# A change to a kernel

A Trainium2 kernel in raw Bass. Each change is traced through the code before it is run; then its result is given, and at the end why.

## The inputs

From the reference program:

~~~python
D_MODEL = 1024
BATCH = 1
SEQ = 256
DEPTH = 2
N_MIXERS = 4
D_FF = 2816
MEM_LEN = 256
X_HEADS = 4
X_HEAD_DIM = 128
X_WIDTH = X_HEADS * X_HEAD_DIM
POOL_WINDOWS = (2, 4, 8, 16)
POOL_GROUPS = len(POOL_WINDOWS)
POOL_GROUP_DIM = D_MODEL // POOL_GROUPS
DIFF_HEAD_DIM = 64
DIFF_HEADS = D_MODEL // (2 * DIFF_HEAD_DIM)
DIFF_QK = DIFF_HEADS * 2 * DIFF_HEAD_DIM
DIFF_V = DIFF_HEADS * 2 * DIFF_HEAD_DIM
Q_BLOCK = 128
MLSTM_HEADS = 4
MLSTM_HEAD_DIM = D_MODEL // MLSTM_HEADS
MLSTM_CONV = 4
MLSTM_CHUNK = 64
GLA_HEADS = 4
GLA_KEY_DIM = D_MODEL // 2 // GLA_HEADS
GLA_VALUE_DIM = D_MODEL // GLA_HEADS
GLA_GATE_RANK = 16
GLA_TAU = 16.0
GLA_CHUNK = 64
NORM_EPS = 1e-6
SUBLN_EPS = 1e-5
POOL_IN = D_MODEL + X_WIDTH
DIFF_IN = 2 * DIFF_QK + DIFF_V + X_WIDTH
MLSTM_IN = 4 * D_MODEL + 2 * MLSTM_HEADS + X_WIDTH
GLA_IN = 2 * GLA_HEADS * GLA_KEY_DIM + 2 * D_MODEL + GLA_GATE_RANK + X_WIDTH
MIX_OUT = D_MODEL + X_WIDTH
DEPTH_2 = 1
N_MEM = 256
NEG_INF = -1e30
def setup_inputs(seed=0):
    out = dict(first_inputs(seed))
    for name, value in second_inputs(seed + 1).items():
        if name != "x":
            out[name + "_2"] = value
    return out
def setup_inputs(seed=0):
    import zlib
    import numpy as np
    out = dict(_drawn_inputs(seed))
    spreads = {}
    factors = {'mem_norm_g': 5.274, 'diff_norm_g': 3.784}
    for name, (base, spread) in spreads.items():
        noise = np.random.default_rng([zlib.crc32(name.encode()), seed]).standard_normal(out[name].shape)
        drawn = base * np.exp(spread * noise) if base else spread * noise
        out[name] = __import__('jax').numpy.asarray(drawn.astype(out[name].dtype))
    for name, factor in factors.items():
        out[name] = (out[name] * factor).astype(out[name].dtype)
    return out
~~~

## The kernel

This version passes the check below. Parts that the changes do not touch are left out, as marked.

~~~python
import math
from contextlib import ExitStack
import numpy as np
import concourse.bass as bass
from concourse import mybir
F32 = mybir.dt.float32
F32R = mybir.dt.float32r
ALU = mybir.AluOpType
ACT = mybir.ActivationFunctionType
AX = mybir.AxisListType
P = 128
D = 1024
S = 256
KT = D // P
D_FF = 2816
MID_TILES = D_FF // P
CHUNK = 2048
POOL_WINDOWS = (2, 4, 8, 16)
RAW = 3
RING = 3
COLS = CHUNK // KT
PAIRS = MID_TILES // 2
MEM_TILE = 0
LAM_INIT = 0.8 - 0.6 * math.exp(-0.3 * 1)
HEADS = 8
# ... lines 26 to 42 left out
def tables():
# ... lines 44 to 76 left out
        lg = np.log(1.0 - 2.0 ** (-5.0 - h))
        d = np.arange(S)[None, :] - p[:, None]
        d = np.where(d >= 0, np.exp(lg * np.maximum(d, 0)), 0.0) * 64 ** -0.5
        decay += [d, d[:, 0:P]]
# ... lines 81 to 89 stand in the diff
        self.chunks = []
        self.bank_reader = []
        self.c = self.e = self.read = self.m = self.y = self.j = self.u = self.aux = 0
        self.acts = 0
# ... lines 94 to 101 left out
        self.acc_taken = None
        self.y_copied = 0
        self.draining = False
        self.acc_j = 0
        self.late_steps = set()
# ... lines 107 to 110 left out
        self.moves, self.move_behind = {}, {}
    def add(self, kind, **k):
        k["kind"] = kind
        self.items.append(k)
        return k
    def chunk(self, kind, source, amid=None, **k):
        self.chunks.append(source)
        item = dict(k, kind=kind, c=self.c, opened=amid is not None)
        if amid:
            self.add("open", chunk=item)
            amid()
        self.items.append(item)
        self.c += 1
        return item
# ... lines 125 to 140 left out
    def prep(self, gain, resid, last_down=None, double=False, wait=False):
        it = self.add("prep", gain=gain, resid=resid, first=self.acts, acts_free=self.acts_users,
                      x_new=self.x_new, y=self.y, y_chunk=self.y_chunk, x_turned=self.x_turned, n=self.stat,
                      double=double, wait=wait)
# ... lines 145 to 149 left out
        self.acc_taken = ("acts_lo", self.acts)
# ... lines 151 to 156 left out
    def mem_prep(self, gain, kts, tiles, source):
        self.add("mem_prep", gain=gain, kts=kts, tiles=tiles, source=source, first=self.mem,
                 users=self.c if source == "mem2" else 0)
        self.mem += len(kts)
    def post_norm(self, gain):
        self.add("post_sums", gain=gain, y=self.y, y_chunk=self.y_chunk, n=self.stat, y_copied=self.y_copied)
        self.y_copied += 4
        self.acc_taken = ("y_copied", self.y_copied)
        self.statistic("y", "y")
    def down(self, source_name, idx, pairs, mid=None):
        for n, (pair, tiles) in enumerate(pairs):
            if n:
                yield
            last = n == len(pairs) - 1
            self.last_down = self.chunk(
                "down", (source_name, idx, "rows", pair), None if last else mid, tiles=tiles, first=(n == 0),
                last=last, mixed=max(self.tile_at[t] for t in tiles), j=self.acc_j, acc_taken=self.acc_taken,
# ... lines 174 to 186 stand in the diff
        self.used("x")
        for t in range(2):
            self.bank_reader.append(("mid_done", 2 * (self.m + p) + t + 1))
# ... lines 190 to 192 left out
    def to_read(self, n):
        for _ in range(n):
            self.read += 1
            self.bank_reader.append(("prod_read", self.read))
# ... lines 197 to 219 stand in the diff
        self.y_chunk = self.c
    def project(self, source, col, dest, at, of="x", mid=None, factors=None):
        self.chunk("cols", (*source, "cols", col), mid, dest=dest, at=at, of=of, e=self.e, factors=factors,
# ... lines 223 to 225 left out
    def project_tokens(self, source, col, dest, at, of="x", mid=None, between=None):
        for k_half in range(2):
            self.chunk("rows_half", (*source, "half", (k_half, col)), mid, e=self.e, k_half=k_half, dest=dest, at=at,
                       of=of, acts=self.acts if of == "x" else self.mem, free=self.bank_free(2))
            self.used(of)
            if between and k_half == 0:
# ... lines 232 to 238 left out
    def ticks(self, groups):
        todo = [[(unit, comp) for unit in group for comp in range(unit["comps"])] for group in groups]
        first, first_u, rest = self.j, self.u, 0
        slot_free, shown = set(), set()
# ... lines 243 to 334 left out
def mem_units(heads, dims, q, layer=0):
    tiles = dims // P
# ... lines 337 to 342 left out
        self.pl, self.units, self.which = pl, units, which
# ... lines 344 to 387 left out
    def downs(slot, name, idx, pairs, between=None):
# ... lines 389 to 392 left out
    tiles = [MEM_TILE + kt for kt in range(KT)]
# ... lines 394 to 410 left out
    slot = slots(ticks)
# ... lines 412 to 434 left out
    down = pl.down("pool_w_out", 0, pairs_of(4, 5, 0, 1, 2, 3))
# ... lines 436 to 455 left out
    slot = slots(ticks, norms)
    def query(pair, mid=slot):
        pl.project(w, pair * COLS, "q", 2 * pair, mid=mid,
                   factors=[2.0 ** (h + 1) * 64 ** -0.5 for h in (2 * pair, 2 * pair + 1)])
    def key(pair, mid=slot):
# ... lines 461 to 508 left out
    slot = slots(ticks, norms)
    def roped_slot(dest, at, which, read, units=()):
# ... lines 511 to 558 left out
    slot = slots(ticks)
# ... lines 560 to 583 left out
    name, idx, how, at = source
    w = inputs[name][idx]
    if how == "gate_up":
        pair, k_half = at
# ... lines 588 to 590 left out
        k_half, col = at
# ... lines 592 to 598 left out
        out.reshape(4, 32, 2, D)[...] = v
    elif how == "rows":
        v = w[2 * P * at:2 * P * (at + 1)].reshape(2, P, D).transpose(1, 0, 2)
        out.reshape(P, 2, D)[...] = v
    else:
        out.reshape(P, 8, COLS)[...] = w.reshape(8, P, COLS).transpose(1, 0, 2)
def build(nc, A, plan):
    items = plan.items
    N = plan.c
    assert len(plan.chunks) == N
    with ExitStack() as ctx:
        def sb(name, shape, dt=F32):
            return ctx.enter_context(nc.sbuf_tensor(name, shape, dt))
        def sem(name):
            return ctx.enter_context(nc.semaphore(name))
        raw = sb("raw", [P, RAW, CHUNK])
# ... lines 615 to 619 left out
        mix_h = sb("mix_h", [P, 12, S], F32R)
        mix_l = sb("mix_l", [P, 12, S], F32R)
# ... lines 622 to 682 left out
        acc_bank = [ctx.enter_context(nc.psum_tensor(f"acc{b}", [P, 512], F32)) for b in range(4)]
        prod_bank = [ctx.enter_context(nc.psum_tensor(f"prod{b}", [P, 512], F32)) for b in range(2)]
        aux = ctx.enter_context(nc.psum_tensor("aux", [P, 512], F32))
        o_bank = ctx.enter_context(nc.psum_tensor("o_bank", [P, 2, S], F32))
        acc = [b[:] for b in acc_bank]
# ... lines 688 to 690 left out
        raw_loaded = [sem(f"raw_loaded{n}") for n in range(RAW)]
# ... lines 692 to 699 left out
        late_tabs_loaded = sem("late_tabs_loaded")
# ... lines 701 to 705 left out
        lo_done = sem("lo_done")
        chunk_used = sem("chunk_used")
# ... lines 708 to 713 left out
        early_blocks_moved = sem("early_blocks_moved")
        late_blocks_moved = sem("late_blocks_moved")
        mid_hi = sem("mid_hi")
        mid_lo = sem("mid_lo")
# ... lines 718 to 752 left out
        by_name = {"acts_lo": acts_lo, "y_copied": y_copied, "exp_done": exp_done, "decayed": decayed,
                   "max_done": max_done, "hn_scaled": hn_scaled, "roped": roped, "mixed": mixed, "gated": gated,
                   "turned_read": turned_read, "rb_done": rb_done, "mid_lo": mid_lo, "aux_done": aux_done,
                   "prod_read": prod_read, "mid_done": mid_done, "turned": turned, "o_done": o_done}
        def score_at(j):
            if j in plan.late_steps:
                return prod_flat[0]
            return score[j % 2]
        def turned_at(unit):
            return aux[:] if unit["late"] else acc[2]
        def output_at(unit):
            if unit["out_tiles"] == 2 or unit["half"] == 0:
                return o_bank[:].rearrange("p a b -> p (a b)")
            return prod_flat[1] if unit["late_v"] else acc[3]
        def group_bank(it, g):
            return (prod[it["e"] % 2], prod[(it["e"] + 1) % 2], aux[:].rearrange("p (a b) -> p a b", a=2), o_bank)[g]
        def reader(engine, told):
            if told:
                engine.wait_ge(by_name[told[0]], told[1])
# ... lines 772 to 777 stand in the diff
            return slice(k * 512, (k + 1) * 512)
        def tokens(t):
            return slice(t * P, (t + 1) * P)
# ... lines 781 to 791 left out
        def _(sp):
            weights = A["weights"]
            sp.dma_start(vecs[:], A["vecs"]).then_inc(vecs_loaded, 16)
            for c in range(2):
                for k in range(4):
                    if k % 2 == 0:
                        kt = 4 * c + k
                        sp.dma_start(q_t[:, kt:kt + 2], A["x_t"][:, kt:kt + 2]).then_inc(xt_loaded[kt // 2], 16)
                    sp.dma_start(raw[:, c, quarter(k)], weights[c][:, quarter(k)]).then_inc(piece_loaded[c][k], 16)
            for k in range(4):
# ... lines 802 to 810 stand in the diff
                    sp.wait_ge(mid_lo, m)
                    move_blocks(sp, (0, 1), early_blocks_moved)
            first = items[-1]["x_new"]
            for b in range(4):
                t, cols = piece(b)
                sp.wait_ge(x_new, first + b + 1)
                sp.dma_start(A["out"][:, t, cols], x[:, t, cols]).then_inc(stored, 16)
            sp.wait_ge(stored, 64)
        @block.gpsimd
        def _(pool):
            pool.memset(mem_v[:, 0, 0:512], 0.0).then_inc(ready, 1)
            state = {"own": 0}
            def own(ins):
                ins.then_inc(pool_step, 1)
                state["own"] += 1
                pool.wait_ge(pool_step, state["own"])
            def statistic(it):
# ... lines 828 to 830 left out
                else:
                    pool.wait_ge(squared, plan.squares[n])
# ... lines 833 to 844 left out
            for it in items:
                kind = it["kind"]
                if kind == "stat":
# ... lines 848 to 853 left out
                    if it["n"] == 0:
                        pool.wait_ge(chunk_used, 1)
                        pool.dma_start(tabs[:, FIRST_TABLES:], A["tabs"][:, FIRST_TABLES:]).then_inc(late_tabs_loaded, 16)
# ... lines 857 to 860 left out
                elif kind == "up" and it["k_half"] and it["m"] in plan.moves:
                    pool.wait_ge(blocks_turned, plan.moves[it["m"]])
                    pool.wait_ge(mid_lo, it["m"])
# ... lines 864 to 882 left out
        def _(pe):
# ... lines 884 to 895 left out
            def token_passes(out, slot, a, still_hi, still_lo, first, last):
                wh, wl = w_hi[:, slot, a:a + 512], w_lo[:, slot, a:a + 512]
                pe.matmul(out, still_hi, wh, start=first, stop=False, skip_group_check=True)
                pe.matmul(out, still_hi, wl, start=False, stop=False, skip_group_check=True)
                return pe.matmul(out, still_lo, wh, start=False, stop=last, skip_group_check=True)
# ... lines 901 to 904 left out
            def turn_half(it, h):
                pe.wait_ge(x_new, it["x_new"] + 2 * h + 2)
                for j in range(2):
                    bank = acc[2 * h + j]
                    for i in range(2):
                        kt = 4 * h + 2 * j + i
                        for t in range(2):
                            mm = pe.transpose(bank[:, i * S + t * P:i * S + (t + 1) * P],
                                              x[:, t, kt * P:(kt + 1) * P], ident)
                    mm.then_inc(x_turned, 1)
# ... lines 915 to 917 left out
            def turn_mid(it):
                pe.wait_ge(mid_done, 2 * it["m"] + 2)
                reader(pe, it["aux_reader"])
                for n in range(2):
                    for t in range(2):
                        mm = pe.transpose(aux[:, n * S + t * P:n * S + (t + 1) * P],
                                          mid_tok[it["m"] % 2][:, t, tokens(n)], ident)
                mm.then_inc(aux_done, 1)
            def columns_chunk(it, parts):
# ... lines 927 to 930 left out
                for kt in [kt for part in parts for kt in range(4 * part, 4 * part + 4)]:
                    if seen[it["of"]] < it["acts"]:
                        pe.wait_ge(lo_done_of, it["acts"] if it["of"] == "mem2" else it["acts"] - KT + kt + 1)
                    for half in range(2):
                        mm = column_passes(bank[:, half], slot, kt * COLS + half * P, hi[:, base + kt],
# ... lines 936 to 938 left out
                if 1 in parts:
                    seen[it["of"]] = it["acts"]
                    mm.then_inc(chunk_used, 1)
            def tokens_chunk(it, parts):
                of = it["of"]
                lo_done_of, hi, lo, base = operand(of)
                slot, k_half = it["c"] % RING, it["k_half"]
                for t in parts:
                    if k_half == 0 and it["c"] != 2:
                        reader(pe, it["free"][t])
                    for k in range(4):
                        kt = 4 * k_half + k
# ... lines 951 to 954 left out
                        mm = token_passes(up_bank(it, t), slot, k * 512, hi[:, base + kt, tokens(t)],
                                          lo[:, base + kt, tokens(t)], kt == 0, kt == KT - 1)
                    if t == 0:
                        if k_half:
                            mm.then_inc(half_done, 1)
                        turn_pending()
                if 1 in parts:
# ... lines 962 to 985 stand in the diff
                reader(pe, it["acc_taken"])
                for j in (it["j"] - 2, it["j"] - 1):
                    reader(pe, plan.score_reader.get(j))
# ... lines 989 to 992 left out
            def group_chunk(it):
                pe.wait_ge(acts_lo, it["acts"])
                for g in range(4):
# ... lines 996 to 999 left out
                    for half in range(2):
                        for n in range(2):
                            mm = column_passes(group_bank(it, g)[:, half], it["c"] % RING,
                                               (2 * g + n) * COLS + half * P, acts_h[:, 2 * g + n],
                                               acts_l[:, 2 * g + n], n == 0, n == 1)
                    mm.then_inc(group_done if g < 3 else chunk_used, 1)
                seen["x"] = it["acts"]
            def chunk(it, parts):
                if 0 in parts:
                    if it["c"] >= RAW:
                        pe.wait_ge(lo_done, it["c"] + 1)
                    for told in it["late_readers"]:
                        reader(pe, told)
                    if it["kind"] == "down":
                        if "mid" in it:
                            pe.wait_ge(mid_lo, it["mid"] + 1)
                        else:
                            pe.wait_ge(mixed, it["mixed"])
                        if it["first"]:
                            free_accumulators(it)
                if it["kind"] == "cols":
                    columns_chunk(it, parts)
                elif it["kind"] == "group":
                    group_chunk(it)
                elif it["kind"] == "down":
                    down_chunk(it, parts)
                else:
                    tokens_chunk(it, parts)
            def scores(it):
# ... lines 1029 to 1039 left out
                for t in range(2):
                    for unit, comp, j in it["S"]:
# ... lines 1042 to 1045 left out
                        if unit["table"] == "decay":
                            at, width = ((0, 256), (256, 128))[t]
                            mm = pe.matmul(bank[:, at:at + width], dests[k][r0:r1, kt, t * P:(t + 1) * P],
                                           dests[q][r0:r1, qt, S - width:S], start=True, stop=True)
                        else:
                            at, width = unit["shape"][t]
                            for n in range(unit["tiles"]):
                                mm = pe.matmul(bank[:, at:at + width], dests[q][r0:r1, qt + n, t * P:(t + 1) * P],
                                               dests[k][r0:r1, kt + n, 0:width], start=(n == 0),
                                               stop=(n == unit["tiles"] - 1))
                        if t == 1:
                            mm.then_inc(score_done, 1)
            def turn_weights(it):
# ... lines 1059 to 1068 left out
                for m in range(2):
                    for t, (at, width) in enumerate(unit["shape"]):
                        if m * P < width:
                            mm = pe.transpose(bank[:, out:out + P], p_slots[j % 3][:, at + m * P:at + (m + 1) * P],
                                              ident)
                            out += P
                mm.then_inc(turned, 1)
            def outputs(it):
# ... lines 1077 to 1098 left out
                for n in range(unit["out_tiles"]):
                    for t in range(2):
                        for unit, j in it["V"]:
# ... lines 1102 to 1109 left out
                            mm = pe.matmul(out[:, to], vt[:, 1, c:c + w], src[:, late], start=False, stop=True,
                                           skip_group_check=True)
                            if n == unit["out_tiles"] - 1:
                                mm.then_inc(o_done, 1)
# ... lines 1114 to 1120 left out
            def first_chunk(it):
                for k in range(4):
                    pe.wait_ge(acts_lo, k + 1)
                    piece_ready(0, k)
                    for t in range(2):
                        mm = token_passes(prod_flat[t], 0, k * 512, acts_h[:, k, tokens(t)], acts_l[:, k, tokens(t)],
                                          k == 0, False)
                mm.then_inc(chunk_used, 1)
# ... lines 1129 to 1135 stand in the diff
                    first_chunk(it)
                elif kind == "open":
                    chunk(it["chunk"], (0,))
                elif kind in ("up", "cols", "rows_half", "down", "group"):
                    chunk(it, (1,) if it.get("opened") else (0, 1))
# ... lines 1141 to 1150 stand in the diff
                    elif it["wait"]:
                        pending.extend(((it, 0), (it, 1)))
                    else:
                        turn_half(it, 0)
                        pending.append((it, 1))
                elif kind == "spread":
                    pe.wait_ge(rstd_done, it["stat"])
                    reader(pe, it["aux_reader"])
                    for t in range(2):
                        mm = pe.matmul(aux[:, t * P:(t + 1) * P], rstd[it["slot"]][:, t:t + 1].broadcast_to([P, P]),
                                       ident, start=True, stop=True)
                    mm.then_inc(aux_done, 1)
                elif kind == "tick":
                    tick(it)
                elif kind == "rope":
                    pe.wait_ge(prod_read, it["read"])
                    reader(pe, it["aux_reader"])
                    pe.matmul(aux[:], table("perm_" + it["which"]),
                              dests[it["dest"]][:, it["at"]:it["at"] + 2, :].rearrange("p a b -> p (a b)"),
                              start=True, stop=True).then_inc(aux_done, 1)
                elif kind == "head_turn":
                    pe.wait_ge(hn_scaled, it["scaled"])
                    reader(pe, it["aux_reader"])
                    for h in range(2):
                        for t in range(2):
                            mm = pe.transpose(aux[:, h * S + t * P:h * S + (t + 1) * P], hn_on[:, h, t], ident)
                    mm.then_inc(aux_done, 1)
        @block.scalar
        def _(act):
            state = {"split": 0, "target": RING}
            def split(c):
                act.wait_ge(raw_loaded[c % RAW], 16 * (c // RAW))
                if c >= RING:
                    act.wait_ge(chunk_used, c - RING + 1)
                act.copy(w_hi[:, c % RING], raw[:, c % RAW]).then_inc(hi_done, 1)
            def flush(upto=None):
                upto = state["target"] if upto is None else upto
                while state["split"] < min(upto, N):
                    split(state["split"])
                    state["split"] += 1
            def square(source, b, n):
                t, cols = piece(b)
# ... lines 1193 to 1198 stand in the diff
                    kt = 2 * bank + i
                    act.activation(acts_h[:, kt], acc[bank][:, i * S:(i + 1) * S], ACT.Copy,
                                   scale=gain_col(it["gain"], kt)).then_inc(acts_hi, 1)
            def split_piece(c, k):
                act.wait_ge(piece_loaded[c][k], 16)
                act.copy(w_hi[:, c, quarter(k)], raw[:, c, quarter(k)]).then_inc(hi_done if k == 3 else piece_hi, 1)
# ... lines 1205 to 1207 left out
            for it in items:
                kind = it["kind"]
                if kind in ("open", "hi"):
# ... lines 1211 to 1216 stand in the diff
                            if t:
                                act.wait_ge(chunk_used, it["c"] + 1)
                            else:
                                act.wait_ge(half_done, it["half"])
# ... lines 1221 to 1234 stand in the diff
                                act.wait_ge(chunk_used, it["c"] + 1)
                            else:
                                act.wait_ge(half_done, it["half"])
# ... lines 1238 to 1242 left out
                    elif kind == "group":
                        for g in range(4):
                            if g < 3:
                                act.wait_ge(group_done, g + 1)
                            else:
                                act.wait_ge(chunk_used, it["c"] + 1)
                            for half in range(2):
                                act.activation(mix_h[:, 2 * g + half], group_bank(it, g)[:, half], ACT.Copy,
# ... lines 1251 to 1260 stand in the diff
                        act.activation(acts_h[:, kt], q_t[:, kt], ACT.Copy, scale=gain_col(it["gain"], kt)
                                       ).then_inc(acts_hi, 1)
                        split_piece(kt // 4, kt % 4)
                    for k in range(4):
                        split_piece(2, k)
                    state["split"] = RAW
                    act.wait_ge(x_loaded, 16)
                    for b in range(4):
                        t, cols = piece(b)
                        ins = square(x[:, t, cols], b, 0)
                    ins.then_inc(squared, 1)
                elif kind == "prep":
                    flush(state["target"] - 1)
                    act.wait_ge(chunk_used, it["acts_free"])
                    act.wait_ge(acts_lo, it["first"])
# ... lines 1276 to 1281 left out
                    for b in (2, 3):
                        act.wait_ge(x_new, it["x_new"] + b + 1)
                        t, cols = piece(b)
                        ins = square(x[:, t, cols], b, it["n"])
                        if b == 2 and it["resid"] != "post":
                            flush()
                    ins.then_inc(squared, 1)
                    acts_pair(it, 2)
                    acts_pair(it, 3)
                elif kind == "second_squares":
                    for b in range(4):
                        act.wait_ge(xf_done, b + 1)
                        t, cols = piece(b)
                        ins = square(x[:, t, cols], b, it["n"])
                    ins.then_inc(squared, 1)
                elif kind == "post_sums":
                    flush(state["target"] - 1)
                    for b in range(4):
                        if b < 3:
                            act.wait_ge(acc_done, it["y"] + b - 2)
                        else:
                            act.wait_ge(chunk_used, it["y_chunk"])
                        square(acc[b], b, it["n"]).then_inc(y_squared, 1)
                elif kind == "mem_squares":
                    act.wait_ge(mem_tok_loaded, 16 * (it["which"] + 1))
                    for b in range(4):
                        t, cols = piece(b)
                        ins = square(mem_tok[:, t, cols], b, it["n"])
                    ins.then_inc(squared, 1)
                elif kind == "mem_prep":
                    act.wait_ge(mem_loaded, 16 if it["source"] == "mem" else 32)
                    if it["users"]:
                        act.wait_ge(chunk_used, it["users"])
                    for kt, tile in zip(it["kts"], it["tiles"]):
                        act.activation(mix_h[:, tile], mem_sources[it["source"]][:, kt], ACT.Copy,
                                       scale=gain_col(it["gain"], kt)).then_inc(mem_hi, 1)
# ... lines 1318 to 1320 left out
                elif kind == "tick":
# ... lines 1322 to 1326 left out
                    for unit, comp, j in it["S"]:
# ... lines 1328 to 1332 left out
                        for t, (at, width) in enumerate(unit["shape"]):
                            ins = act.activation(p_slots[j % 3][:, at:at + width], src[:, at:at + width], ACT.Exp,
# ... lines 1335 to 1343 left out
                elif kind == "pool_split":
                    act.wait_ge(chunk_used, it["acts_free"])
                    act.wait_ge(acts_lo, it["first"])
                    for kt in it["kts"]:
                        act.wait_ge(pooled, 4 - kt // 2)
                        act.copy(acts_h[:, kt], pooled_u[:, kt]).then_inc(acts_hi, 1)
                elif kind == "head_sum":
# ... lines 1351 to 1354 left out
                    for t in range(2):
                        ins = act.activation(hn_unread[:, h % 2, t], output_at(it["unit"])[:, tokens(t)], ACT.Square,
                                             accum_out=hn_ss[:, h % 4, t:t + 1])
                    ins.then_inc(hn_squared, 1)
                elif kind == "head_turn":
                    tile = HN_TILE[it["which"]] + 2 * it["pair"]
                    act.wait_ge(aux_done, it["aux"] + 1)
                    out = mix_h[:, tile:tile + 2].rearrange("p a b -> p (a b)")
                    if it["which"] == "diff":
                        act.activation(out, aux[:], ACT.Copy, scale=lam[:, 9:10]).then_inc(mix_hi, 1)
                    else:
                        act.copy(out, aux[:]).then_inc(mix_hi, 1)
# ... lines 1367 to 1370 left out
        def _(dve):
            state = {"split": 0, "target": RING, "own": 0}
            def split(c):
                dve.wait_ge(hi_done, c + 1)
                dve.tensor_tensor(w_lo[:, c % RING], raw[:, c % RAW], w_hi[:, c % RING].bitcast(F32),
                                  ALU.subtract).then_inc(lo_done, 1)
            def split_piece(c, k):
# ... lines 1378 to 1381 left out
                dve.tensor_tensor(w_lo[:, c, quarter(k)], raw[:, c, quarter(k)], w_hi[:, c, quarter(k)].bitcast(F32),
                                  ALU.subtract).then_inc(lo_done if k == 3 else piece_lo, 1)
            def flush(upto=None):
                upto = state["target"] if upto is None else upto
                while state["split"] < min(upto, N):
                    split(state["split"])
                    state["split"] += 1
            def own(ins):
                ins.then_inc(dve_step, 1)
                state["own"] += 1
                dve.wait_ge(dve_step, state["own"])
            def lo_pair(it, bank):
                dve.wait_ge(acts_hi, it["first"] + 2 * bank + 2)
                for i in range(2):
                    kt = 2 * bank + i
# ... lines 1397 to 1402 stand in the diff
                    dve.scalar_tensor_tensor(out=x[:, t, cols], in0=ybuf[:, t, cols], scalar=rstd["y"][:, t:t + 1],
                                             in1=x[:, t, cols], op0=ALU.mult, op1=ALU.add).then_inc(x_new, 1)
                    return
                if b < 3:
                    dve.wait_ge(acc_done, it["y"] + b - 2)
                else:
                    dve.wait_ge(chunk_used, it["y_chunk"])
                dve.scalar_tensor_tensor(out=x[:, t, cols], in0=acc[b], scalar=it["resid"], in1=x[:, t, cols],
                                         op0=ALU.mult, op1=ALU.add).then_inc(x_new, 1)
            def weights(unit, comp, j):
# ... lines 1413 to 1419 left out
                elif unit["out"] != "norm":
                    dve.wait_ge(exp_done, unit["max_n"][comp])
                    own(dve.reciprocal(small[:, j % 3, 6:8], small[:, j % 3, 4:6]))
                    for t, (at, width) in enumerate(unit["shape"]):
                        ins = dve.tensor_scalar(p[:, at:at + width], p[:, at:at + width], small[:, j % 3, 6 + t:7 + t],
                                                None, ALU.mult)
                    ins.then_inc(weights_done, 1)
                elif comp:
                    dve.wait_ge(exp_done, unit["max_n"][comp])
                    first, second = small[:, (j - 1) % 3, 4:6], small[:, j % 3, 4:6]
# ... lines 1430 to 1435 left out
                    for t, (at, width) in enumerate(unit["shape"]):
                        ins = dve.scalar_tensor_tensor(
                            out=p[:, at:at + width], in0=p[:, at:at + width], scalar=small[:, j % 3, 2 + t:3 + t],
                            in1=p_slots[(j - 1) % 3][:, at:at + width], op0=ALU.mult, op1=ALU.add)
                    ins.then_inc(weights_done, 1)
            def tick(it):
                for unit, comp, j in it["F"]:
                    weights(unit, comp, j)
                for unit in it["L"]:
                    dve.wait_ge(o_hi, unit["o_hi"])
                    for n in range(unit["out_tiles"]):
                        dve.tensor_tensor(mix_l[:, unit["tile"] + n], output_at(unit)[:, n * S:(n + 1) * S],
                                          mix_h[:, unit["tile"] + n].bitcast(F32), ALU.subtract).then_inc(mixed, 1)
                for unit, comp, j in it["S"]:
# ... lines 1450 to 1453 left out
                    if unit["shape"] is FULL:
                        dve.tensor_reduce(small[:, j % 3, 0:2], src.rearrange("p (a b) -> p a b", a=2), AX.X, ALU.max,
                                          negate=True).then_inc(max_done, 1)
                    else:
                        for t, (at, width) in enumerate(unit["shape"]):
                            ins = dve.tensor_tensor_reduce(
# ... lines 1460 to 1462 left out
                        ins.then_inc(max_done, 1)
# ... lines 1464 to 1466 left out
            for it in items:
                kind = it["kind"]
                if kind == "open":
                    flush()
# ... lines 1471 to 1485 stand in the diff
                            if it["turned"] and t == 0:
                                dve.wait_ge(aux_done, it["turned"])
                            out, up, gate = mid_tok[m % 2][:, t], up_bank(it, t)[:, S:2 * S], gate_s[:, t]
                            if m in plan.moves:
# ... lines 1490 to 1493 left out
                        if m in plan.moves:
                            dve.wait_ge(mid_done, 2 * m + 2)
                            dve.transpose(mid_blocks, four[:, 1, :]).then_inc(blocks_turned, 1)
                    elif kind == "rows_half" and it["k_half"] and it["dest"] != "rg":
                        dve.wait_ge(rstd_done, it["stat"])
                        for t in range(2):
                            if t:
                                dve.wait_ge(chunk_used, c + 1)
# ... lines 1502 to 1507 left out
                    elif kind == "cols":
                        dve.wait_ge(rb_done, it["rb"])
                        dve.wait_ge(chunk_used, c + 1)
# ... lines 1511 to 1520 left out
                        else:
                            for n in range(2):
                                ins = dve.scalar_tensor_tensor(out=out[:, n], in0=prod[it["e"] % 2][:, n],
                                                               scalar=factors[n], in1=r, op0=ALU.mult, op1=ALU.mult)
                            ins.then_inc(prod_read, 1)
                    elif kind == "group":
                        for g in range(4):
                            for half in range(2):
                                tile = 2 * g + half
                                dve.wait_ge(mix_hi, it["mix_hi"] + 2 * g + 2)
                                dve.scalar_tensor_tensor(
                                    out=mix_l[:, tile], in0=group_bank(it, g)[:, half],
                                    scalar=gain_col("pool_scale", tile), in1=mix_h[:, tile].bitcast(F32),
# ... lines 1534 to 1545 stand in the diff
                        dve.scalar_tensor_tensor(out=acts_l[:, kt], in0=q_t[:, kt], scalar=gain_col(it["gain"], kt),
                                                 in1=acts_h[:, kt].bitcast(F32), op0=ALU.mult, op1=ALU.subtract
                                                 ).then_inc(acts_lo, 1)
                        split_piece(kt // 4, kt % 4)
                    for k in range(4):
                        split_piece(2, k)
                    state["split"] = RAW
# ... lines 1553 to 1574 left out
                elif kind == "post_sums":
                    dve.wait_ge(gain_row_loaded, 16 * (it["row"] + 1))
                    for b in range(4):
                        t, cols = piece(b)
                        dve.wait_ge(y_squared, it["y_copied"] + b + 1)
                        dve.tensor_tensor(ybuf[:, t, cols], acc[b], grow[:, cols], ALU.mult).then_inc(y_copied, 1)
                    dve.wait_ge(y_copied, it["y_copied"] + 4)
                elif kind == "mem_prep":
                    for n, (kt, tile) in enumerate(zip(it["kts"], it["tiles"])):
                        dve.wait_ge(mem_hi, it["first"] + n + 1)
                        dve.scalar_tensor_tensor(out=mix_l[:, tile], in0=mem_sources[it["source"]][:, kt],
                                                 scalar=gain_col(it["gain"], kt), in1=mix_h[:, tile].bitcast(F32),
                                                 op0=ALU.mult, op1=ALU.subtract).then_inc(mem_lo, 1)
                elif kind == "scale_x":
                    dve.wait_ge(xf_done, 4)
                    dve.wait_ge(rstd_done, it["stat"])
                    for t in range(2):
                        ins = dve.tensor_scalar(x[:, t], x[:, t], rstd["one"][:, t:t + 1], None, ALU.mult)
                    own(ins)
                elif kind == "store":
                    dve.wait_ge(rstd_done, plan.stat)
# ... lines 1596 to 1651 left out
                elif kind == "head_scale":
# ... lines 1653 to 1659 left out
                    else:
                        dve.wait_ge(gated, 2)
                        for t in range(2):
                            ins = dve.scalar_tensor_tensor(out=hn_on[:, h % 2, t], in0=src[:, t],
# ... lines 1664 to 1667 left out
                    tile = HN_TILE[it["which"]] + 2 * it["pair"]
# ... lines 1669 to 1677 left out
    plan.score_reader, plan.squares = {}, {}
# ... lines 1679 to 1688 left out
    for it in plan.items:
        kind = it["kind"]
# ... lines 1691 to 1777 left out
        if kind in ("up", "rows_half"):
# ... lines 1779 to 1788 left out
        if kind in ("cols", "rows_half", "group", "up"):
            it["late_readers"], late_readers = late_readers, []
    assert n["mixed"] == plan.mixed
def kernel(**inputs):
# ... lines 1793 to 1795 left out
    plan = make_plan()
    number(plan)
    weights = np.empty((plan.c, P, CHUNK), np.float32)
    for n, source in enumerate(plan.chunks):
# ... lines 1800 to 1808 left out
    rows = np.stack([gains[name] for name in ("final_norm_g", "g_post_mix", "g_post_cross", "g_post_ffn")])
    rows = np.ascontiguousarray(np.broadcast_to(rows[:, None, :], (4, P, D)))
# ... lines 1811 to 1816 left out
    A = {k: nc.dram_tensor(f"in_{k}_dram", a.shape, F32, kind="ExternalInput").ap() for k, a in arrays.items()}
    A["out"] = nc.dram_tensor("out_dram", (P, 2, D), F32, kind="ExternalOutput").ap()
# ... lines 1819 to 1822 left out
~~~

## The check

Each version is built for the chip and then run in the instruction-level simulator with its race detector on. The run must end, and the outputs must be finite and agree with the reference within bounds. A version can fail by a data race, a semaphore race, a deadlock, NaN or inf, wrong values, a read of memory that it has not written, or a refusal by the build. The simulator fills memory that was never written with NaN and refuses most reads of bytes that still belong to an earlier tile. The race detector takes semaphore waits and drains, with what follows from them, as order. Queue order serves between TensorE's matmuls and transposes, except in the row-tile case below; on another engine it does not order a compute instruction's write after an earlier compute instruction's read, whatever the distance. It also counts as data races, when nothing orders them, two engines on one PSUM bank and 32-partition quadrant, reads included; two matmuls from different row tiles of one tiling mode into one bank and quadrant; and two Pool instructions in which different Q7 cores both read or both write the same 16 partitions, the cores being counted from each operand's start partition. A wait on an engine's compute instruction covers its earlier compute instructions. Most reads of SBUF or PSUM bytes last written under another tensor's name are refused, padding included.

## Change 1, to the kernel above

~~~diff
--- before.py
+++ after.py
@@ -81,9 +81,9 @@
     put("decay", np.concatenate(decay, 1))
     return t
 def by_blocks(m):
-    return m >= PAIRS and m % PAIRS < PAIRS - 1
+    return m >= 4
 def mid_tile(m):
-    return 8 + 2 * (m % 2) if m < PAIRS else 6 + 2 * (m % 3)
+    return 8 + 2 * (m % 2)
 class Plan:
     def __init__(self):
         self.items = []
@@ -174,13 +174,19 @@
                 turn=None)
         self.y += 3
         self.y_chunk = self.c
+    def turn_mid(self, m):
+        self.add("turn_mid", m=m, aux=self.aux)
+        self.aux += 1
     def up(self, source, p):
         for k_half in range(2):
             self.chunk("up", (*source, "gate_up", (p, k_half)), k_half=k_half, e=self.e, m=self.m + p, of="x",
                        acts=self.acts, free=self.bank_free(2))
-            if k_half == 0 and p and not by_blocks(self.m + p - 1):
-                self.add("turn_mid", m=self.m + p - 1, aux=self.aux)
-                self.aux += 1
+            m = self.m + p - 1
+            if p and not by_blocks(m):
+                if m == 1:
+                    self.turn_mid(k_half)
+                elif m and k_half == 0:
+                    self.turn_mid(m)
         if by_blocks(self.m + p):
             self.moves[self.m + p] = len(self.moves) + 1
             self.move_behind[self.c - 1 + 2 + RAW] = self.m + p
@@ -197,23 +203,19 @@
         self.e += n
     def ffn_down(self, source, p):
         m = self.m + p
-        item = self.chunk("down", (*source, "block_rows" if by_blocks(m) else "rows", p), tiles=[mid_tile(m), mid_tile(m) + 1],
-                          first=(p == 0), last=(p == PAIRS - 1), mid=m, j=self.acc_j, acc_taken=self.acc_taken,
-                          turn=None, turn_mid=None)
-        if p == PAIRS - 2:
-            item["turn_mid"] = self.add("turn_mid", m=m + 1, aux=self.aux)
-            self.aux += 1
+        item = self.chunk("down", (*source, "block_rows" if by_blocks(m) else "rows", p), first=(p == 0),
+                          last=(p == PAIRS - 1), mid=m, j=self.acc_j, acc_taken=self.acc_taken, turn=None,
+                          moved=m + 1 if p == PAIRS - 2 else None)
         return item
     def ffn(self, up, down, idx, between=()):
         between = list(between)
-        lag = 2 if by_blocks(self.m) else 1
         for p in range(PAIRS):
             self.up((up, idx), p)
-            if p >= lag:
-                self.ffn_down((down, idx), p - lag)
+            if p >= 2:
+                self.ffn_down((down, idx), p - 2)
             if between and p >= 2:
                 between.pop(0)()
-        for p in range(PAIRS - lag, PAIRS):
+        for p in range(PAIRS - 2, PAIRS):
             self.last_down = self.ffn_down((down, idx), p)
         self.m += PAIRS
         self.y += 3
@@ -772,6 +774,9 @@
         def up_bank(it, t):
             return acc[2 + t] if it["c"] in (2, 3) else prod_flat[(it["e"] + t) % 2]
         moved = mid_moved_to.rearrange("p (a t n j) -> p n t a j", a=4, t=2, n=2)
+        def mid_parts(m):
+            tile = mid_tile(m)
+            return [mix[:, tile:tile + 2] for mix in (mix_h, mix_l)]
         def in_blocks(ap):
             return ap.rearrange("p (t a j) -> p t a j", t=2, a=4)
         def quarter(k):
@@ -802,9 +807,10 @@
                 sp.dma_start(raw[:, 2, quarter(k)], weights[2][:, quarter(k)]).then_inc(piece_loaded[2][k], 16)
             sp.dma_start(x[:], A["x"]).then_inc(x_loaded, 16)
             sp.dma_start(tabs[:, 0:FIRST_TABLES], A["tabs"][:, 0:FIRST_TABLES]).then_inc(tabs_loaded, 16)
-            for c in range(RAW, N):
-                sp.wait_ge(lo_done, c - RAW + 1)
-                sp.dma_start(raw[:, c % RAW], weights[c]).then_inc(raw_loaded[c % RAW], 16)
+            for c in range(RAW, N + RAW):
+                if c < N:
+                    sp.wait_ge(lo_done, c - RAW + 1)
+                    sp.dma_start(raw[:, c % RAW], weights[c]).then_inc(raw_loaded[c % RAW], 16)
                 if c in plan.move_behind:
                     m = plan.move_behind[c]
                     sp.wait_ge(blocks_turned, plan.moves[m])
@@ -962,24 +968,26 @@
                     if k_half:
                         seen[of] = it["acts"]
                     mm.then_inc(chunk_used, 1)
+            def down_tiles(it):
+                if "mid" in it:
+                    return [(part_h, part_l) for part_h, part_l in zip(*[[part[:, n] for n in range(2)]
+                                                                         for part in mid_parts(it["mid"])])]
+                return [(mix_h[:, tile], mix_l[:, tile]) for tile in it["tiles"]]
             def down_chunk(it, parts):
                 slot = it["c"] % RING
                 for b in [b for part in parts for b in (2 * part, 2 * part + 1)]:
                     t = b % 2
                     if b == 2 and it["first"]:
                         free_late_accumulators(it)
-                    if b == 2 and it["c"] == 4:
+                    if b == 2 and it["c"] == 6:
                         pe.wait_ge(mid_done, 4)
-                    for n, tile in enumerate(it["tiles"]):
-                        mm = token_passes(acc[b], slot, n * D + 512 * (b // 2), mix_h[:, tile, tokens(t)],
-                                          mix_l[:, tile, tokens(t)], it["first"] and n == 0, it["last"] and n == 1)
+                    for n, (high, low) in enumerate(down_tiles(it)):
+                        mm = token_passes(acc[b], slot, n * D + 512 * (b // 2), high[:, tokens(t)], low[:, tokens(t)],
+                                          it["first"] and n == 0, it["last"] and n == 1)
                     if it["last"] and b < 3:
                         mm.then_inc(acc_done, 1)
                     if b == 3:
                         mm.then_inc(chunk_used, 1)
-                    if b == 1 and it.get("turn_mid"):
-                        turn_mid(it["turn_mid"])
-                        turned_early.add(it["turn_mid"]["m"])
                     if b == 2 and it["turn"]:
                         turn_half(it["turn"], 0)
             def free_accumulators(it):
@@ -1129,7 +1137,6 @@
             pe.wait_ge(ready, 1)
             for _ in range(6):
                 pe.matmul(aux[:, 0:S], mem_v[:, 0, 0:P], mem_v[:, 0, S:2 * S], start=True, stop=True)
-            turned_early = set()
             for it in items:
                 kind = it["kind"]
                 if kind == "up" and it["c"] == 0:
@@ -1141,10 +1148,7 @@
                 elif kind == "turn_mid":
                     if it["m"] == 0:
                         pe.wait_ge(tabs_loaded, 16)
-                    elif it["m"] == PAIRS - 1:
-                        pe.wait_ge(late_tabs_loaded, 16)
-                    if it["m"] not in turned_early:
-                        turn_mid(it)
+                    turn_mid(it)
                 elif kind == "prep":
                     if it["resid"] != "post":
                         pending.append((it, 1))
@@ -1193,6 +1197,12 @@
                 if b == 0 and n >= 2:
                     act.wait_ge(rstd_done, n - 1)
                 return act.activation(unread[b], source, ACT.Square, accum_out=ss[n % 2][:, t, b // 2:b // 2 + 1])
+            def moved_high(m):
+                act.wait_ge(early_blocks_moved, 128 * plan.moves[m])
+                act.wait_ge(late_blocks_moved, 128 * plan.moves[m])
+                for n in range(2):
+                    ins = act.copy(in_blocks(mid_parts(m)[0][:, n]), moved[:, n])
+                ins.then_inc(mid_hi, 1)
             def acts_pair(it, bank):
                 act.wait_ge(x_turned, it["x_turned"] + bank + 1)
                 for i in range(2):
@@ -1211,6 +1221,9 @@
                     flush()
                 elif kind in ("up", "cols", "rows_half", "down", "group"):
                     flush()
+                    if kind == "down" and it.get("moved") is not None:
+                        act.wait_ge(chunk_used, it["c"])
+                        moved_high(it["moved"])
                     if kind == "rows_half" and it["k_half"] and it["dest"] == "rg":
                         act.wait_ge(rstd_done, it["stat"])
                         for t in range(2):
@@ -1221,14 +1234,8 @@
                             act.activation(rg[:, t], prod_flat[(it["e"] + t) % 2], ACT.Silu,
                                            scale=rstd["x"][:, t:t + 1]).then_inc(gated, 1)
                     elif kind == "up" and it["k_half"]:
-                        m = it["m"] - 1
-                        if m in plan.moves:
-                            tile = mid_tile(m)
-                            act.wait_ge(early_blocks_moved, 128 * plan.moves[m])
-                            act.wait_ge(late_blocks_moved, 128 * plan.moves[m])
-                            for n in range(2):
-                                ins = act.copy(in_blocks(mix_h[:, tile + n]), moved[:, n])
-                            ins.then_inc(mid_hi, 1)
+                        if it["m"] - 1 in plan.moves and it["m"] % PAIRS:
+                            moved_high(it["m"] - 1)
                         act.wait_ge(rstd_done, it["stat"])
                         for t in range(2):
                             if t:
@@ -1251,10 +1258,8 @@
                                                scale=gain_col("pool_scale", 2 * g + half)).then_inc(mix_hi, 1)
                     state["target"] = it["c"] + 1 + RING
                 elif kind == "turn_mid":
-                    m = it["m"]
-                    tile = mid_tile(m)
                     act.wait_ge(aux_done, it["aux"] + 1)
-                    act.copy(mix_h[:, tile:tile + 2].rearrange("p a b -> p (a b)"), aux[:]).then_inc(mid_hi, 1)
+                    act.copy(mid_parts(it["m"])[0].rearrange("p a b -> p (a b)"), aux[:]).then_inc(mid_hi, 1)
                 elif kind == "first_prep":
                     for kt in range(KT):
                         act.wait_ge(xt_loaded[kt // 2], 16)
@@ -1397,6 +1402,13 @@
                     dve.scalar_tensor_tensor(out=acts_l[:, kt], in0=acc[bank][:, i * S:(i + 1) * S],
                                              scalar=gain_col(it["gain"], kt), in1=acts_h[:, kt].bitcast(F32),
                                              op0=ALU.mult, op1=ALU.subtract).then_inc(acts_lo, 1)
+            def moved_low(m):
+                high, low = mid_parts(m)
+                dve.wait_ge(mid_hi, m + 1)
+                for n in range(2):
+                    ins = dve.tensor_tensor(in_blocks(low[:, n]), moved[:, n], in_blocks(high[:, n].bitcast(F32)),
+                                            ALU.subtract)
+                ins.then_inc(mid_lo, 1)
             def add_piece(it, b):
                 t, cols = piece(b)
                 if it["resid"] == "post":
@@ -1471,15 +1483,12 @@
                 elif kind in ("up", "cols", "rows_half", "down", "group"):
                     flush(state["target"] - 1 if kind == "down" and it["turn"] else None)
                     c = it["c"]
+                    if kind == "down" and it.get("moved") is not None:
+                        moved_low(it["moved"])
                     if kind == "up" and it["k_half"]:
                         m = it["m"]
-                        if m - 1 in plan.moves:
-                            tile = mid_tile(m - 1)
-                            dve.wait_ge(mid_hi, m)
-                            for n in range(2):
-                                ins = dve.tensor_tensor(in_blocks(mix_l[:, tile + n]), moved[:, n],
-                                                        in_blocks(mix_h[:, tile + n].bitcast(F32)), ALU.subtract)
-                            ins.then_inc(mid_lo, 1)
+                        if m - 1 in plan.moves and m % PAIRS:
+                            moved_low(m - 1)
                         dve.wait_ge(rstd_done, it["stat"])
                         for t in range(2):
                             dve.wait_ge(silu_done, 2 * m + t + 1)
@@ -1534,12 +1543,9 @@
                                     op0=ALU.mult, op1=ALU.subtract).then_inc(mixed, 1)
                     state["target"] = c + 1 + RING
                 elif kind == "turn_mid":
-                    m = it["m"]
-                    tile = mid_tile(m)
-                    dve.wait_ge(mid_hi, m + 1)
-                    dve.tensor_tensor(mix_l[:, tile:tile + 2].rearrange("p a b -> p (a b)"), aux[:],
-                                      mix_h[:, tile:tile + 2].bitcast(F32).rearrange("p a b -> p (a b)"),
-                                      ALU.subtract).then_inc(mid_lo, 1)
+                    high, low = [part.rearrange("p a b -> p (a b)") for part in mid_parts(it["m"])]
+                    dve.wait_ge(mid_hi, it["m"] + 1)
+                    dve.tensor_tensor(low, aux[:], high.bitcast(F32), ALU.subtract).then_inc(mid_lo, 1)
                 elif kind == "first_prep":
                     for kt in range(KT):
                         dve.wait_ge(acts_hi, kt + 1)
~~~

### Trace

1. Hunks in order.
- `by_blocks`: true from m = 4. `mid_tile`: two slots, tiles 8/9 and 10/11 of `mix_h`/`mix_l`.
- `up`: emission of `turn_mid` items (bank `aux`, `mid_hi`, `mid_lo`).
- `ffn_down`/`ffn`: lag 2 everywhere, `moved=m+1` at p = 9, no `tiles` key.
- `mid_parts` views; SP loop to N + RAW.
- PE: `down_tiles`, the c == 6 wait, early turns removed, and the wait on `late_tabs_loaded` removed.
- ACT: `moved_high`. DVE: `moved_low`. Both are also called at the `moved` down. `turn_mid` is rewritten on both engines.

2. Turn emission, PAIRS = 11. At p = 1, m = 0 is neither 1 nor truthy, so nothing is added. At p = 2, m = 1: k_half 0 adds turn 0 and k_half 1 adds turn 1. p = 3 adds turn 2, p = 4 adds turn 3, and p >= 5 adds none. Mids 4 to 9 move at the following `up` second half, mid 10 at the down with p = 9. Mid 11 has `it["m"] % PAIRS` equal to 0, so mid 10 is not moved twice. `mid_hi` and `mid_lo` thus rise once per mid, in order.

3. Slot reuse for turned mids. Chunks are up0 = 0,1; up1 = 2,3; up2 = 4,5; down0 = 6; up3 = 7,8; down1 = 9. Could turn 2 overwrite tiles 8/9 while down0 reads them? Turn 2 stands after chunk 7. At chunk 7, ACT has target 10 and splits chunk 9 behind `act.wait_ge(chunk_used, c - RING + 1)` = 7, which covers chunk 6. DVE follows through `mid_hi`. Closed.

4. Slot reuse for moved mids. Mid m is written at the second half of up(m+1), chunk c, after down(m-2) at c-2. The flush splits chunk c+2 and waits for `chunk_used` >= c. In the last FFN the latest such chunk is N-4, so chunk N-2 still exists and the wait is real. Mid 10 reuses mid 8's slot at down 9. There the flush may have nothing left, but `act.wait_ge(chunk_used, it["c"])` covers down 8, the chunk directly before. `moved_low` waits for `mid_hi` = m+1. Both writes are ordered.

5. Banks at the start. Chunks 2 and 3 go to acc[2] and acc[3]. The first down is now chunk 6, and `if b == 2 and it["c"] == 6` waits for `mid_done` 4, meaning mids 0 and 1 are both read. The constant agrees with step 3.

6. `mid_tok` reuse. Up2's second half writes `mid_tok[0]`, read by turn 0. DVE has already passed turn 0's `mid_hi` wait, and ACT raised that after `aux_done`. Up3's second half writes `mid_tok[1]`, and turn 1 lies before it likewise. The value of `it["turned"]` is computed in omitted lines. Turn 0 and turn 1 share `aux`; `aux_reader` is computed there too.

7. Does the SP queue hang on the last mids? The key is (second-half chunk of up) + 2 + RAW. For the last FFN's mid 10 it is N-4+5 = N+1, inside `range(RAW, N + RAW)`; for mid 9 it is N-2. At an earlier FFN's key x+5, SP waits for `lo_done` x+3. DVE reaches that in its flush before the second half of up, so before `blocks_turned`. The raw loads for chunks x+3 and x+4, needed by the flushes at down 8 and down 9, precede this move in SP order. The move needs `mid_lo` >= 10, which `moved_low(9)` supplies in up 10. No cycle appears. Pool waits for `mid_lo` >= 4 at m = 4, which turn 3 supplies after up4's first half.

8. Move buffers. The move of m+1 overwrites `moved` only after `mid_lo` m+1, raised by the last read. DVE rewrites `mid_blocks` after `moved_low` of the previous mid, which follows both 128-per-move DMA waits through `mid_hi`. For mid 11 the previous call is the one at down 9. What else shares those bytes during the first FFN stands in omitted lines.

9. Operands. `mid_parts(m)[0][:, n]` is the same SBUF tile as `mix_h[:, tile + n]`. The `bitcast` and the rearrangement exchange order without changing bytes. `down_tiles` zips lists of two high and two low views and gives (high0, low0), (high1, low1), matching the weight halves. Values are unaffected.

10. Waits that left with removed blocks. The PE branch `elif it["m"] == PAIRS - 1: pe.wait_ge(late_tabs_loaded, 16)` goes. Its increment comes from Pool's `dma_start(tabs[:, FIRST_TABLES:], ...)`, issued at the first statistic after `chunk_used` 1. Does another wait order that DMA before its readers? The printed lines hold `late_tabs_loaded` in three places: the declaration, the DMA and this wait. The `m == 0` branch waits only for `tabs_loaded`, which belongs to the columns below FIRST_TABLES, loaded by SP.

11. Readers. PE reads `table("perm_" + it["which"])` in `rope` after waiting on `prod_read` and `aux_reader`. Formerly PE had passed the table wait in the first FFN, at mid 10, and ACT and DVE inherited it by waiting for `aux_done` of that turn. One wait therefore ordered every later table read. Now mid 10 never becomes a `turn_mid`, and the diff adds no replacement. Mids 0 to 3 wait only for the first part.

12. Could something else order the DMA? Pool's later block-move DMAs carry their own semaphore, `late_blocks_moved`. The Trainium skill's page on DMA says two DMAs through the same engine or queue are not ordered in completion, and that the ordering available is the completion semaphore. Elapsed time across the first FFN makes the data likely present, but a race detector counts waits and drains, with what follows from them, not elapsed time. Which tables lie past FIRST_TABLES, and whether an omitted ACT, DVE or Pool line waits on this semaphore, is not printed. A wait placed only in the first FFN's last turn reads like the single gate for all later users.

13. Weighing. Slots, counts, banks and the SP loop close by explicit lines, the tightest being `act.wait_ge(chunk_used, it["c"])` at down 9. The open fault is the lost order between the late-table DMA and its first reader after the first FFN. It needs no special timing to be reported. Values would probably be right, so a data race is what would be met first. The doubt left is an omitted wait elsewhere.

Verdict before the run: it fails with a data race (chance of passing: 38 in 100).

### Result

The version passed the check. It also gave the right result on a Trainium2 chip.

## Why change 1 passed

A near version failed with a data race:

~~~text
RaceCondition: Single-core race (core 0)
WRITE(mix_h) without proper synchronization with prior op READ(mix_h) which is PE instruction #6954, but this WRITE is only synchronized with PE instructions through #6940.
Prior Instruction I-9710 :  PE Matmult out=[dt.float32@acc2_set:[[512, 128], [1, 512]]] in=[dt.float32r@w_lo_set+2560:[[6144, 128], [1, 512]], dt.float32r@mix_h_set+2048:[[3072, 128], [1, 128]]] start_tensor_calc=False stop_tensor_calc=False tile_size=(128, 128) tile_position=(0, 0) 
[cut]
~~~

From that version to this one:

~~~diff
--- before.py
+++ after.py
@@ -1223,4 +1223,5 @@
                     flush()
                     if kind == "down" and it.get("moved") is not None:
+                        act.wait_ge(chunk_used, it["c"])
                         moved_high(it["moved"])
                     if kind == "rows_half" and it["k_half"] and it["dest"] == "rg":
~~~

The tight place is mid 10 of the last FFN. `mid_tile` now returns `8 + 2 * (m % 2)`, so `moved_high` overwrites the tiles of the mid two earlier. The down immediately before, chunk N-3, reads them. The added `act.wait_ge(chunk_used, it["c"])`, with `it["c"]` = N-2, covers chunks up to N-3. The rule is the checker's: a write needs semaphore order after an earlier read on another engine.

Elsewhere `flush()` already gives this order. In the first FFN, down 9 is chunk 31; splitting chunk 33 waits for `chunk_used` 31 and covers chunk 30. In the last FFN, N-1 was split one item earlier, behind `chunk_used` N-3. That covers only chunks up to N-4, and nothing is left to split.

The near version lacked only that wait. Its message fits: `mix_h_set+2048` is tile 8, and `w_lo_set+2560` is ring slot 1 plus 512, read for `acc2`. Chunk 30 uses slot 0, so this is not the first FFN; the last is likely. In a down chunk of 24 matmuls this read is the 14th, and 6940 + 14 = 6954, consistent with synchronization ending just before that chunk. The writer is cut off; `moved_high(it["moved"])` is the likely one.

The trace in hindsight. The forecast was wrong. Step 4 had closed the real risk with the right line, though its "may have nothing left" applies to the last FFN only, as the cap `min(upto, N)` shows.

Steps 10 to 13 went wrong over the removed `pe.wait_ge(late_tabs_loaded, 16)`. The trace assumed that this PE wait was the only gate for every later table read. Step 11 named `table("perm_" + it["which"])` as a reader without any printed line placing that table past `FIRST_TABLES`, and step 12 admitted both this and that other waits were not printed. Step 11 was also false in saying that ACT and DVE inherited the wait through `aux_done` of mid 10's turn: in the old code `down_chunk` ran that turn early, at `b == 1`, and PE met the wait only afterwards, at the `turn_mid` item, where `turned_early` skipped the turn. That turn uses `ident`, whose first use waits only for `tabs_loaded`, so the removed wait did not identify a late-table reader. The printed code showed a lost wait but no unordered access pair, which does not support a race. The pass shows that the checker found no such race; whether another line waits on `late_tabs_loaded` is not printed. The other counts hold.

To carry over. When a buffer rotation shrinks to two slots, check the last reuse separately: a wait inside a prefetch loop capped at N stops protecting once no chunk is left to split. For a removed wait, name the exact unordered pair before forecasting a race.
